# A change to a kernel

A Trainium2 kernel in raw Bass. Each change is traced through the code before it is run; then its result is given, and at the end why.

## The inputs

From the reference program:

~~~python
D_MODEL = 1024
BATCH = 1
SEQ = 256
DEPTH = 1
DEC_BATCH = 8
DEC_SEQ = 8
PAST_LEN = 2048
PAGE_SIZE = 128
GLA_HEADS = 4
GLA_DK = D_MODEL // 8
GLA_DV = D_MODEL // 4
GLA_KEY = GLA_HEADS * GLA_DK
GLA_VAL = GLA_HEADS * GLA_DV
GATE_RANK = 16
GATE_NORMALIZER = 16.0
GLA_CHUNK = 64
RMS_EPS = 1e-6
POOL_GROUPS = 4
POOL_WIDTH = D_MODEL // 2
POOL_GC = POOL_WIDTH // POOL_GROUPS
POOL_WINDOWS = (2, 4, 8, 16)
POOL_WMAX = 16
POOL_BUF = POOL_WMAX - 1
N_EXPERTS = 32
TOP_K = 4
D_FF = D_MODEL
SWIGLU_LIMIT = 7.0
GLU_ALPHA = 1.702
MOE_BLOCK = 128
LN_EPS = 1e-5
DEEPNORM_ALPHA = (2.0 * DEPTH) ** 0.25
DEEPNORM_BETA = (8.0 * DEPTH) ** -0.25
IN_SIZES = (GLA_KEY, GLA_KEY, GLA_VAL, GATE_RANK, GLA_VAL, POOL_WIDTH, D_MODEL, D_MODEL)
N_IN = sum(IN_SIZES)
kernel_name = 'gla_pool_gated_moe_deepnorm_step'
~~~

The reference program's inputs, by name, type and shape:

~~~text
x_prompt: float32 [1, 256, 1024]
x_sample: float32 [8, 8, 1024]
state_gla: float32 [1, 8, 4, 128, 256]
state_pool: float32 [1, 8, 15, 512]
w_in: float32 [1, 1024, 5648]
w_gk2: float32 [1, 16, 512]
b_gk: float32 [1, 512]
gla_norm_w: float32 [1, 256]
w_branch_gla: float32 [1, 1024, 1024]
w_pool_grp: float32 [1, 4, 128, 128]
pool_scale: float32 [1, 512]
w_branch_pool: float32 [1, 512, 1024]
b_gates: float32 [1, 2048]
w_out: float32 [1, 1024, 1024]
ln1_g: float32 [1, 1024]
ln1_b: float32 [1, 1024]
w_router: float32 [1, 1024, 32]
b_router: float32 [1, 32]
w_gu: float32 [1, 32, 1024, 2048]
b_gu: float32 [1, 32, 2048]
w_down: float32 [1, 32, 1024, 1024]
b_down: float32 [1, 32, 1024]
ln2_g: float32 [1, 1024]
ln2_b: float32 [1, 1024]
~~~

## The kernel

This version passes the check below. Parts that the changes do not touch are left out, as marked.

~~~python
from contextlib import ExitStack
import concourse.bass as bass
from concourse import mybir
D = 1024
KC = D // 128
NP, B, L = 256, 8, 8
NS = B * L
NT = NP + NS
HEADS, DK, DV = 4, 128, 256
C = 64
PBUF = 15
WMAX = 16
NE, TOPK = 32, 4
CAP = 64
PASSES = NT // CAP
RANKS = 24
ALPHA = 2.0 ** 0.25
LIMIT, GLU_ALPHA = 7.0, 1.702
RMS_EPS, LN_EPS = 1e-6, 1e-5
# ... lines 20 to 25 stand in the diff
             + [("u", i) for i in range(2)] + [("ba", i) for i in range(4)] + [("gb", i) for i in range(4)]
             + [("bb", i) for i in range(2)]
             + [("out", i) for i in range(4)])
UNIT_NO = {u: n for n, u in enumerate(MIX_UNITS)}
NMIX = len(MIX_UNITS)
# ... lines 31 to 43 stand in the diff
            + [("bb", i) for i in range(8)]
# ... lines 45 to 56 stand in the diff
def constants():
    import numpy as np
    c = np.zeros((128, NCST), np.float32)
    p = np.arange(128)
    def put(name, value):
        at, n = CST[name]
        c[:, at:at + n] = value
    i = np.arange(128)
    put("ident", p[:, None] == i)
    put("ones", 1.0)
# ... lines 67 to 74 stand in the diff
    put("rcnt", np.concatenate([1.0 / np.minimum(2 ** (g + 1), t + 1) for g in range(4)]))
    starts = np.ones((128, HEADS, NT), np.float32)
# ... lines 77 to 81 left out
NID = NE * (PASSES - 1)
XT = 0
QR = 2560
KR = 3840
QE = 5120
KE = 6400
BB = 7680
EE = 8960
GA2 = 9216
# ... lines 91 to 96 stand in the diff
SO = 24064
RMS = SO + 2048
CONST = 26624
BGU = CONST + NCST
COLS = BGU + 512
DEC = COLS + 32
BR = DEC + 48
MISC = BR + 32
ARENA = MISC + 64
H = 0
# ... lines 107 to 118 left out
RK = 12352
GW = 12832
MSK = 12928
LG = 13024
MX = 13120
RT = 13152
# ... lines 125 to 130 stand in the diff
    f32 = mybir.dt.float32
    i32 = mybir.dt.int32
# ... lines 133 to 135 left out
    ds = bass.ds
    with ExitStack() as ctx:
        def sem(name):
            return ctx.enter_context(nc.semaphore(name))
        ar = ctx.enter_context(nc.sbuf_tensor("arena", [128, ARENA], f32))
        ring = ctx.enter_context(nc.sbuf_tensor("ring", [128, RING, UNIT], f32))
        top_idx = ctx.enter_context(nc.sbuf_tensor("top_idx", [128, 8], u32))
        later = ctx.enter_context(nc.sbuf_tensor("later", [1, 2, RANKS], i32))
        n_later = ctx.enter_context(nc.sbuf_tensor("n_later", [1, 8], i32))
        ps = [ctx.enter_context(nc.psum_tensor(f"bank{i}", [128, 512], f32)) for i in range(8)]
        def reg(at, n, *dims, p=128, p0=0):
            v = ar[p0:p0 + p, at:at + n]
            if len(dims) == 1:
                v = v.rearrange("p (a b) -> p a b", a=dims[0])
            if len(dims) == 2:
                v = v.rearrange("p (a b c) -> p a b c", a=dims[0], b=dims[1])
            return v
        def cst(name, p=128, n=None):
            at, full = CST[name]
            return ar[0:p, CONST + at:CONST + at + (n or full)]
        ident = cst("ident")
        xt = reg(XT, KC * NT, KC)
# ... lines 158 to 163 left out
        xr = reg(VR, 3 * D, 3)
# ... lines 165 to 173 left out
        sp_st = reg(SP, 2 * 4 * DV, 2, 4)
        ss_st = [reg(SS, B * DV, B), reg(SO, B * DV, B)]
# ... lines 176 to 180 left out
        po = reg(KR, 4 * NT, 4)
        up_pad = reg(BB, 4 * (PBUF + NP), 4)
# ... lines 183 to 193 stand in the diff
        rows = ar[0:26, KE + 960:KE + 1088]
        bgu_rows = ar[0:NE, G:G + 2048]
        bdn_rows = ar[0:NE, BDR:BDR + D]
        gwt = ar[0:NE, GWT:GWT + NT]
        bgu = reg(BGU, 512, 16)
        cols = reg(COLS, 26)
        dec = reg(DEC, 48, HEADS)
        brt = reg(BR, NE)
        hrow = reg(H, 3 * D, 3)
# ... lines 203 to 214 left out
        rank = reg(RK, 3 * PASSES * NE, 3)
        gw = reg(GW, 3 * NE, 3)
        msk = reg(MSK, 3 * NE, 3)
# ... lines 218 to 223 left out
        mv = reg(MISC + 12, 2)
        rstd = reg(MISC + 14, 1)
# ... lines 226 to 228 left out
        idxf = reg(MISC + 22, 8)
        sm = reg(MISC + 30, 3 * TOPK, 3)
# ... lines 231 to 237 stand in the diff
        cst_in = sem("cst_in")
        small_in = sem("small_in")
        bgu_in = sem("bgu_in")
        starts_in = sem("starts_in")
        ss_in = [sem(f"ss_in{i}") for i in range(HEADS)]
        x_again = sem("x_again")
        late_in = sem("late_in")
        ln1_in = sem("ln1_in")
        ln2_in = sem("ln2_in")
        stored_s = sem("stored_s")
        stored_p = sem("stored_p")
        stored = sem("stored")
        y_stored = sem("y_stored")
        xt_ready = sem("xt_ready")
# ... lines 252 to 268 left out
        ot_ready = sem("ot_ready")
# ... lines 270 to 274 left out
        po_ready = sem("po_ready")
        pg_ready = sem("pg_ready")
        pool_out_ready = sem("pool_out_ready")
        gb_ready = sem("gb_ready")
# ... lines 279 to 285 stand in the diff
        max_ready = sem("max_ready")
        soft4_ready = sem("soft4_ready")
# ... lines 288 to 292 left out
        y_final = sem("y_final")
# ... lines 294 to 301 left out
        up_used = sem("up_used")
        down_used = sem("down_used")
# ... lines 304 to 313 left out
        def full(name):
            n = NO[name]
            return bank_full[n % 8], n // 8 + 1
        def freed(name):
            return bank_free[NO[name] % 8]
        def bank(name):
            return ps[NO[name] % 8]
        def unit_landed(kind, i):
            n = UNIT_NO[(kind, i)]
# ... lines 323 to 332 stand in the diff
                LAST[(kind, i)] = ("vs", i // 2)
            elif kind == "out":
# ... lines 335 to 344 left out
        @block.sync
        def _(sp):
# ... lines 347 to 352 stand in the diff
                dst = ring[:, n % RING, :]
                if kind in COL0:
                    src = w_in[0, :, COL0[kind] + 256 * i:COL0[kind] + 256 * (i + 1)]
                    sp.dma_start(dst.rearrange("p (c n) -> p c n", c=KC),
                                 src.rearrange("(c p) n -> p c n", p=128)).then_inc(filled[n % RING], 16)
                elif kind == "bb":
                    src = w_bpool[0, :, 512 * i:512 * (i + 1)]
                    sp.dma_start(dst.rearrange("p (c n) -> p c n", c=4),
                                 src.rearrange("(c p) n -> p c n", p=128)).then_inc(filled[n % RING], 16)
                else:
                    w = w_bgla if kind == "ba" else w_out
# ... lines 364 to 395 stand in the diff
                with sp.Fori(0, count) as b:
# ... lines 397 to 403 stand in the diff
                sp.dma_start(dst, y[0:n, t, :]).then_inc(y_stored, 16)
            sp.wait_ge(y_stored, 16 * 3)
            sp.wait_ge(stored_s, 16 * 4)
            sp.wait_ge(stored_p, 16 * 4)
        @block.gpsimd
        def _(pool):
            pool.dma_start(bgu_rows, b_gu[0, :, :]).then_inc(bgu_in, 16)
            pool.dma_start(starts, c_starts).then_inc(starts_in, 16)
            pool.dma_start(brt, b_router[0:1, :].broadcast_to([128, NE])).then_inc(starts_in, 16)
            def load_states(h):
                pool.dma_start(ss_st[h % 2], state_gla[0, :, h, :, :].rearrange("b d v -> d b v"))\
                    .then_inc(ss_in[h], 16)
            load_states(0)
            load_states(1)
            for h in range(HEADS):
                pool.wait_ge(sp_ready, 4 * (h + 1))
                pool.dma_start(ngp[0, 0, h, :, :], sp_st[:, h % 2, 3, :]).then_inc(stored_p, 16)
                pool.wait_ge(ss_ready, h + 1)
                pool.dma_start(ngs[0, :, h, :, :].rearrange("b d v -> d b v"), ss_st[h % 2]).then_inc(stored_s, 16)
                if h < 2:
                    pool.wait_ge(stored_s, 16 * (h + 1))
                    load_states(h + 2)
            pool.wait_ge(*full(("kvs", 3, 3)))
            for t, (t0, n) in enumerate(TILES):
                src = x_p[0, t0:t0 + n, :] if t < 2 else x_s.rearrange("b s d -> (b s) d")
                pool.dma_start(xr[0:n, t, :], src).then_inc(x_again, 16)
            pool.wait_ge(stored_p, 16 * 4)
            pool.wait_ge(stored_s, 16 * 4)
# ... lines 432 to 453 stand in the diff
            mm = nc.tensor.matmul
            def claim(name):
                n = NO[name]
# ... lines 457 to 469 stand in the diff
            pe.wait_ge(x_in, 48)
            for c in range(KC):
                o = claim(("xt", c))
# ... lines 473 to 494 stand in the diff
            for c in range(16):
                last = nc.tensor.transpose(o[:, c * NE:(c + 1) * NE], bgu_rows[:, c * 128:(c + 1) * 128],
                                           ident[0:NE, 0:NE])
            last.then_inc(full(("bgt",))[0], 1)
            def tokens_times(kind, j, t, acts):
# ... lines 500 to 504 left out
                last.then_inc(full((kind, j, t))[0], 1)
# ... lines 506 to 537 left out
            for h in range(HEADS):
                for half in range(2):
                    o = claim(("kv", h, half))
                    for c2 in range(2):
                        p0 = half * C
# ... lines 543 to 565 stand in the diff
                    o = claim(("kvs", h, i))
                    for half in range(2):
# ... lines 568 to 628 left out
            for j in range(4):
# ... lines 630 to 642 stand in the diff
            last.then_inc(full(("cnt",))[0], 1)
# ... lines 644 to 650 left out
            def turn_slots(pair_count):
                pe.wait_ge(onehot_w_ready, pair_count)
# ... lines 653 to 662 stand in the diff
                                      w[:, i * D + side * 512:i * D + (side + 1) * 512],
                                      start=j == 0, stop=j == UP_UNITS - 1)
                    last.then_inc(up_used, 1)
            def turn_up(idx):
                pe.wait_ge(hg_ready, idx + 1)
                for c in range(4):
                    nc.tensor.transpose(ps[2][:, c * 128:(c + 1) * 128], hg[:, c * 128:(c + 1) * 128], ident)
                pe.wait_ge(hu_ready, idx + 1)
# ... lines 671 to 688 stand in the diff
                for i in range(6):
                    t, half = i // 2, i % 2
                    t0, n = TILES[t]
                    if i >= 3:
# ... lines 693 to 723 stand in the diff
                last = nc.tensor.transpose(o[0:NE, t0:t0 + n], gw[0:n, t, :], ident[0:n, 0:n])
            last.then_inc(full(("gwt",))[0], 1)
            for i in range(2, 6):
                pe.wait_ge(bank_free[i], LAST_USE[i])
            pe.wait_ge(gwt_ready, 1)
            pe.wait_ge(bgu_in, 32)
            for t, (t0, n) in enumerate(TILES):
                for i in range(2):
                    mm(ps[2 + 2 * t + i][0:n, :], gwt[:, t0:t0 + n], bdn_rows[:, i * 512:(i + 1) * 512],
# ... lines 733 to 740 stand in the diff
            count = pe.value_load(n_later[0:1, 0:1], min_val=0, max_val=RANKS)
            with pe.If(count > 0):
                with pe.Fori(0, count) as loop:
                    b = pe.snap(loop)
                    pe.wait_ge(added, b * 6 + 6 * (NE // 2))
# ... lines 746 to 754 stand in the diff
            A = nc.scalar.activation
            steps = [0]
            def link(ins):
# ... lines 758 to 771 stand in the diff
            act.sem_inc(freed(("lr",)), 1)
            for i in range(4):
                act.wait_ge(*full(("k", i)))
                A(k[:, i, :], bank(("k", i))[:, 0:NT], ACT.Copy).then_inc(freed(("k", i)), 1)
            act.wait_ge(z_ready, 1)
            link(A(ee[:, :, :], ee[:, :, :], ACT.Exp, scale=-1.0))
            A(ee[:, :, :], ee[:, :, :], ACT.Ln, bias=1.0).then_inc(soft_ready, 1)
# ... lines 779 to 858 left out
                act.sem_inc(freed(("grp", g)), 1)
# ... lines 860 to 893 left out
            def pair_of_blocks(pair, last=False):
                e = pair * 2
                swish(e)
                keep_gate(e + 1)
                keep_slots(pair + 1)
                if not last:
                    keep_gathered(pair + 2)
                keep_output(e, 0)
                swish(e + 1)
                if not last:
                    keep_gate(e + 2)
                keep_output(e + 1, 1)
# ... lines 906 to 929 left out
        def _(dve):
            V = nc.vector
            steps = [0]
            def link(ins):
                steps[0] += 1
                ins.then_inc(dve_step, 1)
                dve.wait_ge(dve_step, steps[0])
# ... lines 937 to 940 left out
                V.tensor_copy(xt[:, c, :], bank(("xt", c))[:, 0:NT]).then_inc(xt_ready, 1)
            dve.wait_ge(xt_ready, KC)
            for c in range(KC):
                dve.sem_inc(freed(("xt", c)), 1)
            dve.wait_ge(*full(("cols",)))
            V.tensor_copy(cols, bank(("cols",))[:, 0:26]).then_inc(freed(("cols",)), 1)
# ... lines 947 to 949 left out
                V.tensor_scalar(bb[:, i, :], bank(("gk", i))[:, 0:NT], cols[:, 16 + i:17 + i], None, ALU.add)\
# ... lines 951 to 974 left out
            V.tensor_copy(reg(BGU, 512), bank(("bgt",))[:, :]).then_inc(freed(("bgt",)), 1)
# ... lines 976 to 986 left out
            for h in range(HEADS):
# ... lines 988 to 994 left out
                for c in range(4):
                    name = ("kv", h, c % 2)
                    src = bank(name)[:, (c // 2) * DV:(c // 2 + 1) * DV]
# ... lines 998 to 1005 left out
                dve.sem_inc(freed(("kv", h, 0)), 1)
                dve.sem_inc(freed(("kv", h, 1)), 1)
# ... lines 1008 to 1013 left out
                for b in range(B):
                    name = ("kvs", h, b // 2)
                    ins = V.scalar_tensor_tensor(ss_st[h % 2][:, b, :], ss_st[h % 2][:, b, :], dec[:, h, 4 + b:5 + b],
# ... lines 1017 to 1053 left out
            for g in range(4):
# ... lines 1055 to 1064 left out
                at = CST["rcnt"][0] + CONST + 16 * g
# ... lines 1066 to 1069 left out
                V.scalar_tensor_tensor(po[:, g, NP:NT].rearrange("p (b s) -> p b s", s=L), cs[:, :, PBUF:], w,
                                       us_pad[:, g, :, PBUF:], ALU.mult, ALU.subtract).then_inc(po_ready, 1)
                dve.wait_ge(po_ready, g + 2)
            dve.wait_ge(gb_ready, 1)
            for i in range(8):
                dve.wait_ge(*full(("bb", i)))
                ins = V.tensor_tensor(gb[:, i, :], gb[:, i, :], bank(("bb", i))[:, 0:NT], ALU.mult)
                ins.then_inc(freed(("bb", i)), 1)
                dve.wait_ge(freed(("bb", i)), NO[("bb", i)] // 8 + 1)
                V.tensor_tensor(ga[i], ga[i], gb[:, i, :], ALU.add).then_inc(merged, 1)
            dve.wait_ge(x_again, 48)
            normed = [0]
# ... lines 1082 to 1097 stand in the diff
                dve.wait_ge(*full(("lg", t)))
                link(V.tensor_tensor(lg[0:n, t, :], bank(("lg", t))[0:n, 0:NE], brt[0:n], ALU.add))
                link(V.max(mx[0:n], lg[0:n, t, :]))
                V.max_index(top_idx[0:n, :], mx[0:n], lg[0:n, t, :]).then_inc(freed(("lg", t)), 1)
                dve.wait_ge(freed(("lg", t)), NO[("lg", t)] // 8 + 1)
# ... lines 1103 to 1105 left out
                V.tensor_reduce(msk[0:n, t, :], oh[0:n, t, :, :].rearrange("p i e -> p e i"), mybir.AxisListType.X,
                                ALU.add).then_inc(mask_ready, 1)
# ... lines 1108 to 1114 stand in the diff
                for side in range(2):
                    j = 2 * s + side
                    part = xr[0:NS, 2, j * 256:(j + 1) * 256]
                    last = V.scalar_tensor_tensor(part, part, ALPHA, bank(("outs", s))[side * NS:(side + 1) * NS, 0:256],
                                                  ALU.mult, ALU.add)
# ... lines 1120 to 1126 stand in the diff
                    part = xr[:, t, j * 256:(j + 1) * 256]
                    V.scalar_tensor_tensor(part, part, ALPHA, bank(("out", j, t))[:, 0:256], ALU.mult, ALU.add)\
                        .then_inc(freed(("out", j, t)), 1)
                    dve.wait_ge(freed(("out", j, t)), NO[("out", j, t)] // 8 + 1)
# ... lines 1131 to 1153 stand in the diff
                                           rank[0:n, t, ds(col, 1)], None, ALU.is_equal)
                return last
            def make_onehot_w(half, col, e):
                for t, (t0, n) in enumerate(TILES):
                    last = V.tensor_scalar(onehot_w[0:n, t, half * CAP:(half + 1) * CAP], cst("iota64", p=n),
                                           rank[0:n, t, ds(col, 1)], gw[0:n, t, ds(e, 1)], ALU.is_equal, ALU.mult)
                return last
            def keep_up(idx):
                dve.wait_ge(up_used, (idx + 1) * UP_UNITS)
                V.tensor_copy(hu, ps[1][:, :]).then_inc(hu_ready, 1)
            def gated(idx, e, base):
                dve.wait_ge(turned, idx + 1)
                for i, dst in ((0, g1), (1, u1)):
                    bias = bgu[:, 8 * i:8 * i + 8, ds(e, 1)].rearrange("p (h c) a -> p h c a", h=2)
# ... lines 1168 to 1180 left out
            def add_pieces(pair):
                for i in range(6):
                    t, half = i // 2, i % 2
# ... lines 1184 to 1187 left out
            def pair_of_blocks(pair, first=False, last=False):
                e = pair * 2
                gated(e, e, e * 4)
                if not first:
                    add_pieces(pair - 1)
                    dve.wait_ge(slots_turned, pair)
                make_onehot_w(0, e, e)
                make_onehot_w(1, e + 1, e + 1).then_inc(onehot_w_ready, 1)
                if not last:
                    dve.wait_ge(gathered, pair + 1)
                    make_onehot(0, e + 2)
                    make_onehot(1, e + 3).then_inc(onehot_ready, 1)
                keep_up(e + 1)
                gated(e + 1, e + 1, e * 4 + 4)
                if not last:
# ... lines 1203 to 1208 stand in the diff
            link(last)
# ... lines 1210 to 1232 left out
            for r in range(RANKS // 8):
                src = found[:, (r % 2) * NID:(r % 2 + 1) * NID]
                dst = found[:, (1 - r % 2) * NID:(2 - r % 2) * NID]
# ... lines 1236 to 1241 left out
            dve.sem_inc(freed(("cnt",)), 1)
            dve.wait_ge(*full(("gwt",)))
            V.tensor_copy(gwt, bank(("gwt",))[0:NE, 0:NT]).then_inc(gwt_ready, 1)
            dve.wait_ge(gwt_ready, 1)
            dve.sem_inc(freed(("gwt",)), 1)
# ... lines 1247 to 1257 left out
            count = dve.value_load(n_later[0:1, 0:1], min_val=0, max_val=RANKS)
# ... lines 1259 to 1273 left out
            dve.wait_ge(ln2_in, 32)
            dve.wait_ge(added, 6 * (NE // 2))
# ... lines 1276 to 1282 stand in the diff
OUTPUTS = [(1, NP, D), (B, L, D), (1, 1, HEADS, DK, DV), (1, 1, PBUF, 512), (1, B, HEADS, DK, DV), (1, B, PBUF, 512)]
def kernel(**inputs):
# ... lines 1285 to 1300 left out
~~~

## The check

Each version is built for the chip and then run in the instruction-level simulator with its race detector on. The run must end, and the outputs must be finite and agree with the reference within bounds. A version can fail by a data race, a semaphore race, a deadlock, NaN or inf, wrong values, a read of memory that it has not written, or a refusal by the build. The simulator fills memory that was never written with NaN and refuses most reads of bytes that still belong to an earlier tile.

## Change 1, to the kernel above

~~~diff
--- before.py
+++ after.py
@@ -20,6 +20,8 @@
 TILES = [(0, 128), (128, 128), (256, 64)]
 ORDER = (2, 0, 1)
 RING = 12
+MORE = 4
+SLOTS = RING + MORE
 UNIT = 2048
 MIX_UNITS = ([("k", i) for i in range(2)] + [("q", i) for i in range(2)] + [("v", i) for i in range(4)]
              + [(kind, i) for i in range(4) for kind in ("g", "ga")]
@@ -31,13 +33,12 @@
 UP_UNITS, DOWN_UNITS = KC, KC // 2
 EXP_UNITS = UP_UNITS + DOWN_UNITS
 COL0 = {"q": 0, "k": 512, "v": 1024, "lr": 2048, "g": 2064, "u": 3088, "ga": 3600, "gb": 4624}
-PRODUCTS = ([("xt", i) for i in range(KC)] + [("cols",), ("lr",)]
-            + [("k", i) for i in range(4)] + [("gk", i) for i in range(4)] + [("q", i) for i in range(4)]
-            + [("bgt",)]
+PRODUCTS = ([("xt", i) for i in range(KC)] + [("k", i) for i in range(4)] + [("lr",), ("cols",)] + [("q", 0)]
+            + [("gk", i) for i in range(4)] + [("q", i) for i in range(1, 4)] + [("bgt",)]
             + [x for s in range(2) for x in [("v", j, t) for j in (2 * s, 2 * s + 1) for t in range(2)] + [("vs", s)]]
             + [("a", t) for t in range(3)] + [("kt", t) for t in range(3)]
             + [x for h in range(HEADS) for x in
-               [("kv", h, 0), ("kv", h, 1), ("g", 2 * h), ("g", 2 * h + 1), ("o", h, 0), ("o", h, 1)]
+               [("kv", h, 0), ("kv", h, 1), ("o", h, 0), ("o", h, 1), ("g", 2 * h), ("g", 2 * h + 1)]
                + [("kvs", h, i) for i in range(4)] + [("ga", 2 * h), ("ga", 2 * h + 1), ("rms", h)]]
             + [("u", i) for i in range(4)] + [("ba", i) for i in range(8)]
             + [("pb",), ("up",), ("us",)] + [("gb", i) for i in range(8)] + [("grp", i) for i in range(4)]
@@ -45,12 +46,21 @@
             + [("outs", 0), ("outs", 1)] + [("out", j, 0) for j in range(4)]
             + [("ht", 2, 0), ("ht", 2, 1), ("lg", 2)] + [("out", j, 1) for j in range(4)]
             + [x for t in range(2) for x in [("ht", t, 0), ("ht", t, 1), ("lg", t)]]
-            + [("rk", t) for t in range(3)] + [("cnt",), ("gwt",)])
+            + [("rk",), ("cnt",), ("gwt",)])
 NO = {p: n for n, p in enumerate(PRODUCTS)}
-LAST_USE = [len([n for n in range(len(PRODUCTS)) if n % 8 == i]) for i in range(8)]
+LAST_USE = [len(range(i, len(PRODUCTS), 8)) for i in range(8)]
+def unit_at(n):
+    if n < UP_UNITS:
+        return True, 0, n
+    if n >= NE * EXP_UNITS - DOWN_UNITS:
+        return False, NE - 1, n - (NE * EXP_UNITS - DOWN_UNITS)
+    e, r = divmod(n - UP_UNITS, EXP_UNITS)
+    return (True, e + 1, r) if r < UP_UNITS else (False, e, r - UP_UNITS)
+UNIT_SEQ = {unit_at(n): n for n in range(NE * EXP_UNITS)}
+PERIOD = 4
 CST = {}
 NCST = 0
-for _name, _n in (("ident", 128), ("ones", 128), ("pmask", 128), ("smask", 64), ("before", 128),
+for _name, _n in (("ident", 128), ("ones", 128), ("pmask", 128), ("smask", 64), ("upto", 128),
                   ("iota64", 64), ("iota32", 32), ("bmask", B), ("rcnt", 64)):
     CST[_name] = (NCST, _n)
     NCST += _n
@@ -67,8 +77,8 @@
     put("pmask", (p[:, None] // C == i // C) & (p[:, None] <= i))
     j = np.arange(64)
     put("smask", (p[:, None] // L == j // L) & (p[:, None] <= j))
-    put("before", p[:, None] < i)
-    put("iota64", j)
+    put("upto", p[:, None] <= i)
+    put("iota64", j + 1.0)
     put("iota32", np.arange(32))
     put("bmask", p[:, None] // L == np.arange(B))
     t = np.arange(16)
@@ -91,6 +101,7 @@
 VR = 10240
 KLT = 13312
 OT = 14848
+WRT = GA2 + 640
 SP = 17408
 SS = 19456
 G = 21504
@@ -125,6 +136,8 @@
 LISTS = 13536
 GWT = 14120
 BDR = 14440
+LN2 = BDR + D
+MORE_SLOTS = 18432
 def build(nc, x_p, x_s, state_gla, state_pool, w_in, w_gk2, b_gk, gla_norm_w, w_bgla, w_grp, pool_scale,
           w_bpool, b_gates, w_out, ln1_g, ln1_b, w_router, b_router, w_gu, b_gu, w_down, b_down, ln2_g, ln2_b,
           c_cols, c_starts, c_lists, y_p, y_s, ngp, npp, ngs, nps):
@@ -183,11 +196,11 @@
         us_pad = reg(KLT, 4 * B * (PBUF + L), 4, B)
         spb = reg(SP, 512, p=B * PBUF)
         wgrp = reg(SP + 512, 512, 4)
-        wrt = reg(SP + 1024, 256, KC)
-        pool_out_p = ar[0:PBUF, SP + 1280:SP + 1792]
+        wrt = reg(WRT, 256, KC)
+        pool_out_p = ar[0:PBUF, SP + 1024:SP + 1536]
         pool_out_s = ar[0:NS, SS:SS + 512]
-        ln_g = reg(G, D)
-        ln_b = reg(G + D, D)
+        ln1 = (reg(KR, D), reg(BB, D))
+        ln2 = (reg(LN2, D), reg(LN2 + D, D))
         wlr = reg(KE, KC * 16, KC)
         wgk2 = ar[0:16, KE + 128:KE + 640]
         lrt = ar[0:16, KE + 640:KE + 960]
@@ -231,7 +244,7 @@
         rsum = reg(MISC + 42, 3)
         top24 = ar[0:1, LISTS + 4 * NID:LISTS + 4 * NID + RANKS]
         low = ar[0:1, LISTS + 4 * NID + RANKS:LISTS + 4 * NID + 2 * RANKS]
-        filled = [sem(f"slot{i}_filled") for i in range(RING)]
+        filled = [sem(f"slot{i}_filled") for i in range(SLOTS)]
         bank_full = [sem(f"bank{i}_full") for i in range(8)]
         bank_free = [sem(f"bank{i}_free") for i in range(8)]
         x_in = sem("x_in")
@@ -279,7 +292,6 @@
         var_ready = sem("var_ready")
         std_ready = sem("std_ready")
         h_ready = sem("h_ready")
-        ln_read = sem("ln_read")
         ln_step = sem("ln_step")
         ht_ready = sem("ht_ready")
         mask_ready = sem("mask_ready")
@@ -323,10 +335,20 @@
             return filled[n % RING], 16 * (n // RING + 1)
         def unit(kind, i):
             return ring[:, UNIT_NO[(kind, i)] % RING, :]
-        def slot_of(j):
-            return (NMIX + j) % RING
-        def slot_count(idx, j):
-            return idx * 16 + 16 * ((NMIX + j) // RING + 1)
+        POSITIONS = [RING + i for i in range(MORE)] + [(NMIX + i) % RING for i in range(RING)]
+        MIX_FILLS = [len(range(s, NMIX, RING)) if s < RING else 0 for s in range(SLOTS)]
+        def slot_view(pos):
+            s = POSITIONS[pos]
+            if s < RING:
+                return ring[:, s, :]
+            return reg(MORE_SLOTS + (s - RING) * UNIT, UNIT)
+        def landed(n, m=None):
+            s = POSITIONS[n % SLOTS]
+            value = 16 * (MIX_FILLS[s] + n // SLOTS + 1)
+            return filled[s], value if m is None else m * (16 * PERIOD * EXP_UNITS // SLOTS) + value
+        def landed_later(pos, b):
+            s = POSITIONS[pos]
+            return filled[s], b * 16 + 16 * (MIX_FILLS[s] + NE * EXP_UNITS // SLOTS + 1)
         LAST = {}
         for kind, i in MIX_UNITS:
             if kind == "v":
@@ -347,6 +369,14 @@
             for t, (t0, n) in enumerate(TILES):
                 src = x_p[0, t0:t0 + n, :] if t < 2 else x_s.rearrange("b s d -> (b s) d")
                 sp.dma_start(xr[0:n, t, :], src).then_inc(x_in, 16)
+            sp.dma_start(ar[:, CONST:CONST + NCST], c_cols).then_inc(cst_in, 16)
+            sp.dma_start(wlr, w_in[0, :, COL0["lr"]:COL0["lr"] + 16].rearrange("(c p) n -> p c n", p=128))\
+                .then_inc(small_in, 16)
+            sp.dma_start(wgk2, w_gk2[0, :, :]).then_inc(small_in, 16)
+            at = 0
+            for vec, n in ((b_gates, 16), (b_gk, 4), (gla_norm_w, 2), (pool_scale, 4)):
+                sp.dma_start(rows[at:at + n, :], vec[0, :].rearrange("(c p) -> c p", p=128)).then_inc(small_in, 16)
+                at += n
             for n, (kind, i) in enumerate(MIX_UNITS):
                 if n >= RING:
                     sp.wait_ge(*full(LAST[MIX_UNITS[n - RING]]))
@@ -364,32 +394,41 @@
                     src = w[0, :, 256 * i:256 * (i + 1)]
                     sp.dma_start(dst.rearrange("p (c n) -> p c n", c=KC),
                                  src.rearrange("(c p) n -> p c n", p=128)).then_inc(filled[n % RING], 16)
-            def load_unit(e, j):
-                s = slot_of(j)
-                if j < UP_UNITS:
+            def load_unit(is_up, e, j, pos):
+                s = POSITIONS[pos]
+                dst = slot_view(pos)
+                if is_up:
                     src = w_gu[0, ds(e, 1), j * 128:(j + 1) * 128, :].rearrange("e p n -> p (e n)")
-                    sp.dma_start(ring[:, s, :], src).then_inc(filled[s], 16)
+                    sp.dma_start(dst, src).then_inc(filled[s], 16)
                 else:
-                    r = (j - UP_UNITS) * 256
-                    src = w_down[0, ds(e, 1), r:r + 256, :].rearrange("e (c p) n -> p (e c) n", p=128)
-                    sp.dma_start(ring[:, s, :].rearrange("p (c n) -> p c n", c=2), src).then_inc(filled[s], 16)
-            for j in range(EXP_UNITS):
-                sp.wait_ge(*full(LAST[MIX_UNITS[NMIX + j - RING]]))
-                load_unit(0, j)
-            for j in range(UP_UNITS):
-                sp.wait_ge(up_used, j + 1)
-                load_unit(1, j)
-            with sp.Fori(1, NE - 1) as idx:
-                e = sp.snap(idx)
-                for j in range(UP_UNITS):
-                    sp.wait_ge(up_used, e * UP_UNITS + j + 1)
-                    load_unit(e + 1, j)
-                for j in range(DOWN_UNITS):
-                    sp.wait_ge(down_used, (e - 1) * DOWN_UNITS + j + 1)
-                    load_unit(e, UP_UNITS + j)
-            for j in range(DOWN_UNITS):
-                sp.wait_ge(down_used, (NE - 2) * DOWN_UNITS + j + 1)
-                load_unit(NE - 1, UP_UNITS + j)
+                    src = w_down[0, ds(e, 1), j * 256:(j + 1) * 256, :].rearrange("e (c p) n -> p (e c) n", p=128)
+                    sp.dma_start(dst.rearrange("p (c n) -> p c n", c=2), src).then_inc(filled[s], 16)
+            def next_unit(n, m=None):
+                was_up, e, j = unit_at(n - SLOTS)
+                count = e * (UP_UNITS if was_up else DOWN_UNITS) + j + 1
+                if m is not None:
+                    count = m * (PERIOD * (UP_UNITS if was_up else DOWN_UNITS)) + count
+                sp.wait_ge(up_used if was_up else down_used, count)
+                is_up, e, j = unit_at(n)
+                load_unit(is_up, e if m is None else m * PERIOD + e, j, n % SLOTS)
+            sp.wait_ge(stored_s, 16 * HEADS)
+            sp.wait_ge(stored_p, 16 * HEADS)
+            sp.wait_ge(po_ready, 5)
+            sp.wait_ge(stored, 16 * 2)
+            sp.wait_ge(late_in, 16 * (3 + B))
+            for n in range(SLOTS):
+                if n >= MORE:
+                    sp.wait_ge(*full(LAST[MIX_UNITS[NMIX - RING + n - MORE]]))
+                load_unit(*unit_at(n), n)
+            first = UNIT_SEQ[(True, 3, 0)]
+            for n in range(SLOTS, first):
+                next_unit(n)
+            with sp.Fori(0, (NE - 3) // PERIOD) as loop:
+                m = sp.snap(loop)
+                for n in range(first, first + PERIOD * EXP_UNITS):
+                    next_unit(n, m)
+            for n in range(first + (NE - 3) // PERIOD * PERIOD * EXP_UNITS, NE * EXP_UNITS):
+                next_unit(n)
             sp.wait_ge(lists_ready, 1)
             count = sp.value_load(n_later[0:1, 0:1], min_val=0, max_val=RANKS)
             with sp.If(count > 0):
@@ -397,7 +436,7 @@
                     e = sp.value_load(later[0:1, 1, ds(b, 1)], min_val=0, max_val=NE - 1)
                     sp.wait_ge(down_used, b * DOWN_UNITS + NE * DOWN_UNITS)
                     for j in range(EXP_UNITS):
-                        load_unit(e, j)
+                        load_unit(j < UP_UNITS, e, j if j < UP_UNITS else j - UP_UNITS, j)
             for t, (t0, n) in enumerate(TILES):
                 sp.wait_ge(y_final, 2 * t + 2)
                 dst = y_p[0, t0:t0 + n, :] if t < 2 else y_s.rearrange("b s d -> (b s) d")
@@ -432,22 +471,20 @@
             pool.dma_start(spb, state_pool[0, :, :, :].rearrange("b r c -> (b r) c")).then_inc(late_in, 16)
             pool.dma_start(wgrp, w_grp[0, :, :, :].rearrange("g c d -> c g d")).then_inc(late_in, 16)
             pool.dma_start(wrt, w_router[0, :, :].rearrange("(c p) n -> p c n", p=128)).then_inc(late_in, 16)
-            pool.wait_ge(ot_ready, HEADS)
-            pool.dma_start(ln_g, ln1_g[0:1, :].broadcast_to([128, D])).then_inc(ln1_in, 16)
-            pool.dma_start(ln_b, ln1_b[0:1, :].broadcast_to([128, D])).then_inc(ln1_in, 16)
             pool.dma_start(nps[0, :, 0:PBUF - L, :], state_pool[0, :, L:PBUF, :]).then_inc(stored, 16)
             pool.wait_ge(pool_out_ready, 2)
             pool.dma_start(npp[0, 0, :, :], pool_out_p).then_inc(stored, 16)
             for b in range(B):
                 pool.dma_start(nps[0, b, PBUF - L:PBUF, :], pool_out_s[b * L:(b + 1) * L, :]).then_inc(late_in, 16)
             pool.wait_ge(late_in, 16 * (3 + B))
-            pool.wait_ge(pg_ready, 4)
+            pool.wait_ge(*full(("grp", 3)))
+            pool.dma_start(ln1[0], ln1_g[0:1, :].broadcast_to([128, D])).then_inc(ln1_in, 16)
+            pool.dma_start(ln1[1], ln1_b[0:1, :].broadcast_to([128, D])).then_inc(ln1_in, 16)
             pool.dma_start(lists, c_lists).then_inc(late_in, 16)
             pool.wait_ge(*full(("lg", 1)))
             pool.dma_start(bdn_rows, b_down[0, :, :]).then_inc(bgu_in, 16)
-            pool.wait_ge(ln_read, 1)
-            pool.dma_start(ln_g, ln2_g[0:1, :].broadcast_to([128, D])).then_inc(ln2_in, 16)
-            pool.dma_start(ln_b, ln2_b[0:1, :].broadcast_to([128, D])).then_inc(ln2_in, 16)
+            pool.dma_start(ln2[0], ln2_g[0:1, :].broadcast_to([128, D])).then_inc(ln2_in, 16)
+            pool.dma_start(ln2[1], ln2_b[0:1, :].broadcast_to([128, D])).then_inc(ln2_in, 16)
             pool.wait_ge(stored, 16 * 2)
         @block.tensor
         def _(pe):
@@ -457,13 +494,15 @@
                 if n >= 8:
                     pe.wait_ge(bank_free[n % 8], n // 8)
                 return ps[n % 8]
-            def weights_times(kind, i, rhs, chunks=KC, cols_per_unit=2):
+            def weights_times(kind, i, rhs, chunks=KC, cols_per_unit=2, between=None):
                 w = unit(kind, i // cols_per_unit).rearrange("p (c n) -> p c n", c=chunks)
                 if i % cols_per_unit == 0:
                     pe.wait_ge(*unit_landed(kind, i // cols_per_unit))
                 o = claim((kind, i))
                 f0 = (i % cols_per_unit) * 128
                 for c in range(chunks):
+                    if between is not None:
+                        between(c)
                     last = mm(o[:, 0:NT], w[:, c, f0:f0 + 128], rhs[:, c, :], start=c == 0, stop=c == chunks - 1)
                 last.then_inc(full((kind, i))[0], 1)
             pe.wait_ge(cst_in, 16)
@@ -473,22 +512,23 @@
                 for t, (t0, n) in enumerate(TILES):
                     last = nc.tensor.transpose(o[:, t0:t0 + n], xr[0:n, t, c * 128:(c + 1) * 128], ident[0:n, 0:n])
                 last.then_inc(full(("xt", c))[0], 1)
+            pe.wait_ge(xt_ready, KC)
+            for i in range(4):
+                weights_times("k", i, xt)
             pe.wait_ge(small_in, 16 * 6)
-            o = claim(("cols",))
-            nc.tensor.transpose(o[:, 0:26], rows, ident[0:26, 0:26]).then_inc(full(("cols",))[0], 1)
-            pe.wait_ge(xt_ready, KC)
             o = claim(("lr",))
             for c in range(KC):
                 last = mm(o[0:16, 0:NT], wlr[:, c, :], xt[:, c, :], start=c == 0, stop=c == KC - 1)
             last.then_inc(full(("lr",))[0], 1)
-            for i in range(4):
-                weights_times("k", i, xt)
+            o = claim(("cols",))
+            nc.tensor.transpose(o[:, 0:26], rows, ident[0:26, 0:26]).then_inc(full(("cols",))[0], 1)
+            weights_times("q", 0, xt)
             pe.wait_ge(lr_ready, 1)
             for i in range(4):
                 o = claim(("gk", i))
                 mm(o[:, 0:NT], wgk2[:, i * 128:(i + 1) * 128], lrt, start=True, stop=True)\
                     .then_inc(full(("gk", i))[0], 1)
-            for i in range(4):
+            for i in range(1, 4):
                 weights_times("q", i, xt)
             pe.wait_ge(bgu_in, 16)
             o = claim(("bgt",))
@@ -543,23 +583,27 @@
                         last = mm(o[:, c2 * DV:(c2 + 1) * DV], klt[p0:p0 + C, c2, h * 128:(h + 1) * 128],
                                   v[p0:p0 + C, c2, h * DV:(h + 1) * DV], start=True, stop=True)
                     last.then_inc(full(("kv", h, half))[0], 1)
-                weights_times("g", 2 * h, xt)
-                weights_times("g", 2 * h + 1, xt)
+                outs = [claim(("o", h, vc)) for vc in range(2)]
+                pe.wait_ge(ss_in[h], 16)
+                def old_states(vc):
+                    def one(b):
+                        s0 = NP + b * L
+                        mm(outs[vc][:, s0:s0 + L], ss_st[h % 2][:, b, vc * 128:(vc + 1) * 128],
+                           q[:, h, s0:s0 + L], start=b == 0, stop=False, skip_group_check=True)
+                    return one
+                weights_times("g", 2 * h, xt, between=old_states(0))
+                weights_times("g", 2 * h + 1, xt, between=old_states(1))
                 pe.wait_ge(sp_ready, 4 * (h + 1))
-                pe.wait_ge(ss_in[h], 16)
                 for vc in range(2):
-                    o = claim(("o", h, vc))
+                    o = outs[vc]
                     f0 = h * DV + vc * 128
                     for t, (t0, n) in enumerate(TILES):
                         mm(o[:, t0:t0 + n], v[0:n, t, f0:f0 + 128], at_[0:n, t, h * n:(h + 1) * n],
-                           start=t == 0, stop=False, skip_group_check=True)
+                           start=False, stop=False, skip_group_check=True)
                     for c in range(1, NP // C):
-                        mm(o[:, c * C:(c + 1) * C], sp_st[:, h % 2, c - 1, vc * 128:(vc + 1) * 128],
-                           q[:, h, c * C:(c + 1) * C], start=False, stop=False, skip_group_check=True)
-                    for b in range(B):
-                        s0 = NP + b * L
-                        last = mm(o[:, s0:s0 + L], ss_st[h % 2][:, b, vc * 128:(vc + 1) * 128],
-                                  q[:, h, s0:s0 + L], start=False, stop=b == B - 1, skip_group_check=True)
+                        last = mm(o[:, c * C:(c + 1) * C], sp_st[:, h % 2, c - 1, vc * 128:(vc + 1) * 128],
+                                  q[:, h, c * C:(c + 1) * C], start=False, stop=c == NP // C - 1,
+                                  skip_group_check=True)
                     last.then_inc(full(("o", h, vc))[0], 1)
                 pe.wait_ge(klm_ready, h + 1)
                 for i in range(4):
@@ -630,13 +674,13 @@
                 tokens_times("out", j, 1, ga)
             turn_h(0, 3, 4)
             turn_h(1, 5, 6)
-            pe.wait_ge(mask_ready, 3)
-            for t, (t0, n) in enumerate(TILES):
-                o = claim(("rk", t))
+            pe.wait_ge(mask_ready, 4)
+            o = claim(("rk",))
+            for t, (t0, n) in enumerate(TILES):
                 for s in range(t):
-                    mm(o[0:n, 0:NE], cst("ones", n=n), msk[:, s, :], start=s == 0, stop=False)
-                mm(o[0:n, 0:NE], cst("before", p=n, n=n), msk[0:n, t, :], start=t == 0, stop=True)\
-                    .then_inc(full(("rk", t))[0], 1)
+                    mm(o[:, t * NE:(t + 1) * NE], cst("ones"), msk[:, s, :], start=s == 0, stop=False)
+                last = mm(o[:, t * NE:(t + 1) * NE], cst("upto", p=n), msk[0:n, t, :], start=t == 0, stop=True)
+            last.then_inc(full(("rk",))[0], 1)
             o = claim(("cnt",))
             for t, (t0, n) in enumerate(TILES):
                 last = mm(o[0:1, 0:NE], cst("ones", p=n, n=1), msk[0:n, t, :], start=t == 0, stop=t == 2)
@@ -653,10 +697,11 @@
                 for t, (t0, n) in enumerate(TILES):
                     last = nc.tensor.transpose(ps[5][:, t0:t0 + n], onehot_w[0:n, t, :], ident[0:n, 0:n])
                 last.then_inc(slots_turned, 1)
-            def expert_up(idx, half):
+            def expert_up(where, half):
                 for j in range(UP_UNITS):
-                    pe.wait_ge(filled[slot_of(j)], slot_count(idx, j))
-                    w = ring[:, slot_of(j), :]
+                    pos, landing = where(j)
+                    pe.wait_ge(*landing)
+                    w = slot_view(pos)
                     for i in range(2):
                         for side in range(2):
                             last = mm(ps[i][side * CAP:(side + 1) * CAP, :], xgt[:, j, half * CAP:(half + 1) * CAP],
@@ -671,18 +716,23 @@
                 for c in range(4):
                     last = nc.tensor.transpose(ps[3][:, c * 128:(c + 1) * 128], hu[:, c * 128:(c + 1) * 128], ident)
                 last.then_inc(turned, 1)
-            def expert_down(idx):
+            def expert_down(idx, where):
                 pe.wait_ge(act_ready, idx + 1)
                 for j in range(DOWN_UNITS):
-                    s = slot_of(UP_UNITS + j)
-                    pe.wait_ge(filled[s], slot_count(idx, UP_UNITS + j))
-                    w = ring[:, s, :].rearrange("p (c n) -> p c n", c=2)
+                    pos, landing = where(j)
+                    pe.wait_ge(*landing)
+                    w = slot_view(pos).rearrange("p (c n) -> p c n", c=2)
                     for c in range(2):
                         for side in range(2):
                             last = mm(ps[4][side * CAP:(side + 1) * CAP, :], actt[:, 2 * j + c, :],
                                       w[:, c, side * 512:(side + 1) * 512], start=j == 0 and c == 0,
                                       stop=j == DOWN_UNITS - 1 and c == 1)
                     last.then_inc(down_used, 1)
+            def units(is_up, e, m=None):
+                def where(j):
+                    n = UNIT_SEQ[(is_up, e, j)]
+                    return n % SLOTS, landed(n, m)
+                return where
             def scatter(pair, blocks):
                 pe.wait_ge(res_ready, blocks)
                 pe.wait_ge(slot_ready, pair + 1)
@@ -693,31 +743,32 @@
                         pe.wait_ge(added, pair * 6 + i - 2)
                     mm(ps[5 + i % 3][0:n, :], slot_t[:, t0:t0 + n], res[:, half * 512:(half + 1) * 512],
                        start=True, stop=True).then_inc(pieces, 1)
-            def pair_of_blocks(pair, first=False, last=False):
-                e = pair * 2
+            def pair_of_blocks(p, m=None, first=False, last=False):
+                pair = p if m is None else m * 2 + p
+                e = 2 * p if m is None else m * 4 + 2 * p
                 turn_up(e)
                 if not first:
                     scatter(pair - 1, e)
-                expert_up(e + 1, 1)
+                expert_up(units(True, 2 * p + 1, m), 1)
                 turn_slots(pair + 1)
                 if not last:
                     if not first:
                         pe.wait_ge(added, pair * 6)
                     gather(pair + 2)
-                expert_down(e)
+                expert_down(e, units(False, 2 * p, m))
                 turn_up(e + 1)
                 if not last:
                     pe.wait_ge(xgt_ready, pair + 2)
-                    expert_up(e + 2, 0)
+                    expert_up(units(True, 2 * p + 2, m), 0)
                 pe.wait_ge(res_ready, e + 1)
-                expert_down(e + 1)
+                expert_down(e + 1, units(False, 2 * p + 1, m))
             for i in (6, 7):
                 pe.wait_ge(bank_free[i], LAST_USE[i])
             gather(1)
             for i in (0, 1):
                 pe.wait_ge(bank_free[i], LAST_USE[i])
             pe.wait_ge(xgt_ready, 1)
-            expert_up(0, 0)
+            expert_up(units(True, 0), 0)
             pe.wait_ge(soft4_done, 1)
             o = claim(("gwt",))
             for t, (t0, n) in enumerate(TILES):
@@ -733,8 +784,10 @@
                        start=True, stop=True).then_inc(yb_full, 1)
             pe.wait_ge(yb_used, 6)
             pair_of_blocks(0, first=True)
-            with pe.Fori(1, NE // 2 - 1) as pair:
-                pair_of_blocks(pe.snap(pair))
+            with pe.Fori(0, NE // PERIOD - 1) as loop:
+                m = pe.snap(loop)
+                pair_of_blocks(1, m)
+                pair_of_blocks(2, m)
             pair_of_blocks(NE // 2 - 1, last=True)
             scatter(NE // 2 - 1, NE)
             pe.wait_ge(lists_ready, 1)
@@ -746,9 +799,9 @@
                     gather(b + NE // 2 + 1)
                     turn_slots(b + NE // 2 + 1)
                     pe.wait_ge(xgt_ready, b + NE // 2 + 1)
-                    expert_up(b + NE, 0)
+                    expert_up(lambda j: (j, landed_later(j, b)), 0)
                     turn_up(b + NE)
-                    expert_down(b + NE)
+                    expert_down(b + NE, lambda j: (UP_UNITS + j, landed_later(UP_UNITS + j, b)))
                     scatter(b + NE // 2, b + NE + 1)
         @block.scalar
         def _(act):
@@ -758,14 +811,6 @@
                 steps[0] += 1
                 ins.then_inc(act_step, 1)
                 act.wait_ge(act_step, steps[0])
-            act.dma_start(ar[:, CONST:CONST + NCST], c_cols).then_inc(cst_in, 16)
-            act.dma_start(wlr, w_in[0, :, COL0["lr"]:COL0["lr"] + 16].rearrange("(c p) n -> p c n", p=128))\
-                .then_inc(small_in, 16)
-            act.dma_start(wgk2, w_gk2[0, :, :]).then_inc(small_in, 16)
-            at = 0
-            for vec, n in ((b_gates, 16), (b_gk, 4), (gla_norm_w, 2), (pool_scale, 4)):
-                act.dma_start(rows[at:at + n, :], vec[0, :].rearrange("(c p) -> c p", p=128)).then_inc(small_in, 16)
-                at += n
             act.wait_ge(*full(("lr",)))
             A(lrt, bank(("lr",))[0:16, 0:NT], ACT.Copy).then_inc(lr_ready, 1)
             act.wait_ge(lr_ready, 1)
@@ -1082,16 +1127,16 @@
             def stats(src, n, half):
                 V.bn_stats(st6[0:n, half, :], src[:, half * 512:(half + 1) * 512]).then_inc(ln_step, 1)
                 normed[0] += 1
-            def layer_norm(src, dst, n, count, done):
+            def layer_norm(src, dst, n, count, done, gain, bias):
                 dve.wait_ge(ln_step, normed[0])
                 V.bn_aggr(mv[0:n], st6[0:n, :, :]).then_inc(var_ready, 1)
                 dve.wait_ge(var_ready, count)
-                link(V.scalar_tensor_tensor(dst, src, mv[0:n, 0:1], ln_g[0:n], ALU.subtract, ALU.mult))
+                link(V.scalar_tensor_tensor(dst, src, mv[0:n, 0:1], gain[0:n], ALU.subtract, ALU.mult))
                 dve.wait_ge(std_ready, count)
                 link(V.reciprocal(rstd[0:n], rstd[0:n]))
                 for half in range(2):
                     d = dst[:, half * 512:(half + 1) * 512]
-                    V.scalar_tensor_tensor(d, d, rstd[0:n], ln_b[0:n, half * 512:(half + 1) * 512],
+                    V.scalar_tensor_tensor(d, d, rstd[0:n], bias[0:n, half * 512:(half + 1) * 512],
                                            ALU.mult, ALU.add).then_inc(done, 1)
             def route(i, t):
                 n = TILES[t][1]
@@ -1108,7 +1153,7 @@
                 V.tensor_scalar(lg[0:n, t, 0:TOPK], mx[0:n, 0:TOPK], mx[0:n, 0:1], None, ALU.subtract)\
                     .then_inc(max_ready, 1)
                 dve.wait_ge(max_ready, i + 1)
-                dve.wait_ge(mask_ready, i + 1)
+                dve.wait_ge(mask_ready, i + 2)
             dve.wait_ge(ln1_in, 32)
             for s in range(2):
                 dve.wait_ge(*full(("outs", s)))
@@ -1120,7 +1165,7 @@
                 last.then_inc(freed(("outs", s)), 1)
                 dve.wait_ge(freed(("outs", s)), NO[("outs", s)] // 8 + 1)
                 stats(xr[0:NS, 2, :], NS, s)
-            layer_norm(xr[0:NS, 2, :], hrow[0:NS, 2, :], NS, 1, h_ready)
+            layer_norm(xr[0:NS, 2, :], hrow[0:NS, 2, :], NS, 1, h_ready, *ln1)
             for t in range(2):
                 for j in range(4):
                     dve.wait_ge(*full(("out", j, t)))
@@ -1131,23 +1176,16 @@
                     if j % 2:
                         stats(xr[:, t, :], 128, j // 2)
                     if t == 1 and j == 0:
+                        V.memset(msk[NS:, 2, :], 0.0).then_inc(mask_ready, 1)
                         route(0, 2)
-                layer_norm(xr[:, t, :], hrow[:, t, :], 128, t + 2, h_ready)
+                layer_norm(xr[:, t, :], hrow[:, t, :], 128, t + 2, h_ready, *ln1)
             dve.wait_ge(h_ready, 6)
-            dve.sem_inc(ln_read, 1)
             route(1, 0)
             route(2, 1)
-            for t, (t0, n) in enumerate(TILES):
-                dve.wait_ge(*full(("rk", t)))
-                link(V.scalar_tensor_tensor(rank[0:n, t, 0:NE], bank(("rk", t))[0:n, 0:NE], 1.0, msk[0:n, t, :],
-                                            ALU.add, ALU.mult))
-                link(V.tensor_scalar(rank[0:n, t, 0:NE], rank[0:n, t, 0:NE], -1.0, None, ALU.add))
-                for p in range(1, PASSES):
-                    last = V.tensor_scalar(rank[0:n, t, p * NE:(p + 1) * NE], rank[0:n, t, 0:NE], -float(CAP * p),
-                                           None, ALU.add)
-                last.then_inc(freed(("rk", t)), 1)
-            for t in range(3):
-                dve.wait_ge(freed(("rk", t)), NO[("rk", t)] // 8 + 1)
+            dve.wait_ge(*full(("rk",)))
+            V.tensor_tensor(rank[:, :, 0:NE], bank(("rk",))[:, 0:3 * NE].rearrange("p (t e) -> p t e", t=3), msk,
+                            ALU.mult).then_inc(freed(("rk",)), 1)
+            dve.wait_ge(freed(("rk",)), NO[("rk",)] // 8 + 1)
             def make_onehot(half, col):
                 for t, (t0, n) in enumerate(TILES):
                     last = V.tensor_scalar(onehot[0:n, t, half * CAP:(half + 1) * CAP], cst("iota64", p=n),
@@ -1203,6 +1241,9 @@
                     keep_up(e + 2)
             make_onehot(0, 0)
             make_onehot(1, 1).then_inc(onehot_ready, 1)
+            for p in range(1, PASSES):
+                last = V.tensor_scalar(rank[:, :, p * NE:(p + 1) * NE], rank[:, :, 0:NE], -float(CAP * p), None, ALU.add)
+            link(last)
             dve.wait_ge(soft4_ready, 3)
             for t, (t0, n) in enumerate(TILES):
                 last = V.reduce_sum(rsum[0:n, t:t + 1], sm[0:n, t, :], mybir.AxisListType.X)
@@ -1276,7 +1317,7 @@
             for t, (t0, n) in enumerate(TILES):
                 for half in range(2):
                     stats(y[0:n, t, :], n, half)
-                layer_norm(y[0:n, t, :], y[0:n, t, :], n, t + 4, y_final)
+                layer_norm(y[0:n, t, :], y[0:n, t, :], n, t + 4, y_final, *ln2)
 INPUTS = ["x_prompt", "x_sample", "state_gla", "state_pool", "w_in", "w_gk2", "b_gk", "gla_norm_w", "w_branch_gla",
           "w_pool_grp", "pool_scale", "w_branch_pool", "b_gates", "w_out", "ln1_g", "ln1_b", "w_router", "b_router",
           "w_gu", "b_gu", "w_down", "b_down", "ln2_g", "ln2_b"]
~~~

### Trace

1. The hunks in order, without judgement.
- Constants: `MORE = 4`, `SLOTS = 16`.
- `PRODUCTS`: k before lr and cols, `("q", 0)` before gk, o before g in each head, one `("rk",)` for three. This moves banks and `bank_full`/`bank_free` counts.
- `unit_at`, `UNIT_SEQ`, `PERIOD`; `before` becomes `upto`; `iota64` holds 1..64.
- Addresses: `WRT`, `LN2`, `MORE_SLOTS`, `pool_out_p`, `ln1`, `ln2`; `filled` grows to 16 and `ln_read` goes.
- Slot arithmetic: `POSITIONS`, `MIX_FILLS`, `landed`, `landed_later`.
- sync: takes the constant loads from scalar; new expert loading.
- gpsimd: ln1 and lists wait on grp 3, ln2 loses its `ln_read` wait.
- tensor: new order, old-state matmuls between g's, one rank bank, loop of two pairs.
- vector: msk memset, inclusive rank, later rank passes, gain and bias arguments.

2. Bank numbers. Counts: xt 8, k 12, lr 12 and cols 13 (numbers), q0 14, gk 15-18, q1-3 19-21, bgt 22, v/vs 23-32, a and kt 33-38, four heads of 13 to 90, u 91-94, ba 95-102, pb/up/us 103-105, gb 106-113, grp 114-117, bb 118-125, outs 126-127, out 128-131, ht/lg 132-134, out 135-138, 139-144, rk 145, cnt 146, gwt 147. Does an early `LAST_USE` wait include a product not yet issued? gather(1) waits on banks 6 and 7, `expert_up` on 0 and 1; cnt is in bank 2, gwt in bank 3, rk in bank 1, freed by the rank multiply before the one-hots. After gwt the waits cover banks 2-5, and vector frees cnt and then gwt. No cycle.

3. Front order. Scalar waits for lr, then evacuates k. The tensor engine fills k in banks 0-3, lr in 4, cols in 5, q0 in 6, then waits `lr_ready`. gk1 (16, bank 0) needs k0 (8) freed, which scalar does after lr without needing gk. q0 is freed before bgt (22, bank 6) needs it if its evacuation needs only q, k and gk; those lines are left out, but v (26, formerly q0's bank successor) made a like demand. `small_in` gets 2 + 4 loads, equal to `16 * 6`; `cst_in` one.

4. Heads. Claims run o0, o1, then g0 and g1 inside `weights_times`, matching the new list. Head 1: kv 52-53, o 54-55 wait on kvs 46-47, g 56-57 on kvs3 48 and ga 49; all were issued a head earlier. `between(c)` runs c = 0..7, which is b = 0..7 since KC = B = 8. The first matmul of each o bank has `start=b == 0` and writes columns 256:264. The Trainium skill's PSUM page says this clears the bank's written bits in the written quadrants and leaves other columns to overwrite on first write, so the later `start=False` writes to 0:256 overwrite, and the 256:320 write adds onto the old-state terms. Interleaved g groups are in other banks. Nothing is lost.

5. Does the earlier read of `ss_st` precede its load? `pe.wait_ge(ss_in[h], 16)` stands before it. For h = 2 the load needs `ss_ready` 1, made from head 0's kvs, so there is no cycle. The in-place update by vector needs kvs of the same head, issued after these reads on the same tensor queue.

6. Addresses. `MORE_SLOTS` 18432 + 4·2048 = 26624 = `CONST`. `LN2` 15464..17512 ends below 18432; lists end at 13536 + 512 + 48 = 14096, below `GWT`. `WRT` 9856..10112 lies below `VR`. `wgrp` ends at 18432, where `pool_out_p` starts.

7. Who still uses the extra slots at first fill? sp_st, ss_st: `stored_p` and `stored_s` at 64. `pool_out_p`: `stored` 32. `pool_out_s`: `late_in` 16·11 (spb, wgrp, wrt, 8 stores; lists is issued only after gpsimd's own wait for 176). g and the rms area: `po_ready` 5 is its last value, `dve.wait_ge(po_ready, g + 2)` at g = 3. By product order pb follows ba, which reads ot made from g; so those reads are over. Lines placing gb, pg and cs are left out; the verdict cannot rest on them.

8. ln1. KR 3840..4864 is po, BB 7680..8704 is up_pad. `full(("grp", 3))` comes from the last matmul reading po, so every po was computed from up_pad first. Later writers in that range have hidden addresses.

9. Slots. `POSITIONS` = 12-15, 8-11, 0-7. `MIX_FILLS` is 3 for slots 0-7, 2 for 8-11, 0 above (NMIX = 32). n = 4 waits for mix unit 20, slot 8, and `POSITIONS[4]` = 8. n = 15 waits unit 31, slot 7. Agreement throughout.

10. Sequence. n 0-7 is up 0, 8-15 up 1, 16-19 down 0, 20-27 up 2, 28-31 down 1; `first` = 32, up 3. The tensor engine consumes up 0, up 1, down 0, up 2, down 1: same order. The sync loop has 7 trips of 48 units, 32..367, tail 368..383 (up 31, down 30, down 31). At n = 32, m = 0 it waits `down_used` 1 for unit 16; at m = 3 it waits 3·16 + 1 = 49, down 12 unit 0, which is unit 160 = 176 - 16. 48 is a multiple of 16, so positions hold.

11. Consumer: pairs 1..14 from m·2 + p, p = 1, 2, m = 0..6. Each trip fills every slot three times, 48, and `16 * PERIOD * EXP_UNITS // SLOTS` = 48. Last trip, up 30: n = 68 + 288 = 356, in range. The later loop: 384/16 = 24 fills, then b + 1 more at positions 0-11, after `down_used` 128 + 4b. Each slot has one load in flight, so the DMA page's warning about a shared semaphore does not apply.

12. Rank. Inclusive count times mask gives 1.. for members and 0 otherwise; iota 1..64 matches only members, and subtracting 64p preserves that. Hidden iota64 uses cannot be tested. Three groups in one bank each finish before the next `start`; clearing bits leaves the earlier columns' data. Output is 128 partitions for every t, and `msk[NS:, 2, :]` is zeroed before the whole-tile multiply, so no NaN enters. The multiply has one PSUM input.

13. `mask_ready`: memset 1, routes 2, 3, 4; waits `i + 2` and 4 agree. The memset's bytes lie in xr tile 2, partitions 64-127, which hold no tokens. Passes 1-4 are written before `link(last)` and only later blocks read them.

14. Forecast: the printed lines show no fault. The riskiest access is the first fill of the extra slots over g, SO and the pool buffers, closed by `sp.wait_ge(po_ready, 5)` with the store waits. Residual risk lies in hidden addresses against ln1, wrt and those slots. The version is expected to pass.

Verdict before the run: it passes the check (chance of passing: 77 in 100).

### Result

The version passed the check.

## Why change 1 passed

A near version failed with a data race:

~~~text
RaceCondition: Single-core race (core 0)
WRITE(ring) without proper synchronization with prior op READ(ring) which is PE instruction #1228, but this WRITE is only synchronized with PE instructions through #1227. The current op is SDMA packets on HWDGE queue of SP (qSPDynamicHW) engines 0,1,2,3,4,5,6,7,8,9,10,11,12,13,14,15 (#110 on engine 0).
Prior Instruction I-2373 :  PE Matmult wait:S[slot8_filled]>=R[PE_tmp_2293] out=[dt.float32@bank4_set:[[512, 64], [1, 512]]] in=[dt.float32@ring_set+16384:[[24576, 128], [1, 512]], dt.float32@arena_set+7936:[[28056, 128], [1, 64]]] start_tensor_calc=True stop_tensor_calc=False tile_size=(128, 64) tile_position=(0, 0) 
[cut]
~~~

From that version to this one:

~~~diff
--- before.py
+++ after.py
@@ -421,12 +421,12 @@
                     sp.wait_ge(*full(LAST[MIX_UNITS[NMIX - RING + n - MORE]]))
                 load_unit(*unit_at(n), n)
-            first = UNIT_SEQ[(True, 2, 0)]
+            first = UNIT_SEQ[(True, 3, 0)]
             for n in range(SLOTS, first):
                 next_unit(n)
-            with sp.Fori(0, (NE - 2) // PERIOD) as loop:
+            with sp.Fori(0, (NE - 3) // PERIOD) as loop:
                 m = sp.snap(loop)
                 for n in range(first, first + PERIOD * EXP_UNITS):
                     next_unit(n, m)
-            for n in range(first + (NE - 2) // PERIOD * PERIOD * EXP_UNITS, NE * EXP_UNITS):
+            for n in range(first + (NE - 3) // PERIOD * PERIOD * EXP_UNITS, NE * EXP_UNITS):
                 next_unit(n)
             sp.wait_ge(lists_ready, 1)
~~~

The easiest place to break is `next_unit(n, m)`. It fixes the semaphore and base count from `unit_at(n - SLOTS)`, then adds only multiples of the trip number. The code therefore requires the predecessor units to have a period of 48.

`UP_UNITS` is 8, so units 0-7 are up 0 with no down block among them; the 12-unit pattern starts at 8. `first = UNIT_SEQ[(True, 3, 0)]` is 32, so the first predecessor is 16 (down 0), and all later ones stay in the pattern.

The near version began at 20. The predecessors of 20-23 are units 4-7, up 0, so the loop waits on `up_used`. At m = 1, n = 68 reuses the place of unit 52, down 3 unit 0. The wait is `up_used` 37, met during up 4, which the tensor engine issues before down 3. Position 4 is slot 8.

The message agrees: the matmul read waits on `slot8_filled`, starts at `ring_set+16384` (8·2048), writes bank 4 and has `start_tensor_calc=True`, as the first down matmul does. Only down e with e = 3, 7, ... puts unit 0 in slot 8. Down 3 against load 68 is the pair: the SP queue carries 10 opening loads and 32 mix units first, so load 68, counted from 0, is the message's `#110`. With 32, n = 68 waits `down_used` 13 at m = 0.

On a chip. No chip run of this version is shown, and a pass in the simulator leaves that open.

The trace in hindsight. Step 10 decided it: n = 32 at m = 3 waits for 49 on `down_used`, and unit 160 is down 12 unit 0, so the wait names the real predecessor. It sampled one n and did not state why the start at 32 matters: predecessors below 8 break the pattern. Step 11's consumer counts recount correctly: 48 per trip, and 356 for up 30.

Step 14 ranked the extra slots' first fill as riskiest, not this loop. Steps 3, 7, 8 and 12 leaned on left-out lines (q0 evacuation; gb, pg and cs; later writers near ln1; other `iota64` uses). The pass settles those doubts for the simulator's run.

To carry over. When ring waits move into a loop that adds a fixed count per trip, compare the unit each wait stands for with the slot's true previous unit on trips 0 and 1, above all where an irregular opening run lies behind the first trip.
